# A change to a kernel

A Trainium2 kernel in raw Bass. Each change is traced through the code before it is run; then its result is given, and at the end why.

## The inputs

From the reference program:

~~~python
D_MODEL = 1024
BATCH = 1
SEQ = 512
DEPTH = 2
CHUNK = 64
GDN_HEADS = 8
GDN_DK = 128
GDN_DV = 128
GDN_CONV = 4
GDN_QK = GDN_HEADS * GDN_DK
GDN_V = GDN_HEADS * GDN_DV
GDN_IN = 2 * GDN_QK + 2 * GDN_V + 2 * GDN_HEADS
GDN_DT_MIN = 1e-3
GDN_DT_MAX = 1e-1
S5_GROUP = 16
S5_GROUPS = D_MODEL // S5_GROUP
S5_STATE = 64
S5_DT_MIN = 1e-3
S5_DT_MAX = 1e-1
D_FF = 11 * D_MODEL // 4
N_EXPERTS = 8
TOP_K = 2
D_FF_EXPERT = D_FF // 2
N_EVEN = (DEPTH + 1) // 2
N_ODD = DEPTH // 2
ALPHA = (2 * DEPTH) ** 0.25
BETA_INIT = (8 * DEPTH) ** -0.25
LN_EPS = 1e-5
NORM_EPS = 1e-6
HEAD_DIM = 64
A_HEADS = 6
A_NOPE = 64
A_ROPE = 32
A_V = 64
Q_LORA = 768
KV_LORA = 256
ROPE_THETA = 10000.0
B_HEADS = 6
DILATED_PATTERNS = ((128, 1), (512, 4), (2048, 16))
C_HEADS = 4
IDX_HEADS = 8
IDX_DIM = 64
TOPK_MAX = 256
Q_BLOCK = 128
A_WIDTH = A_HEADS * A_V
B_WIDTH = B_HEADS * HEAD_DIM
C_WIDTH = C_HEADS * HEAD_DIM
MIX_WIDTH = A_WIDTH + B_WIDTH + C_WIDTH
N_ALIBI = B_HEADS + C_HEADS
def setup_inputs(seed=0):
    out = dict(first_inputs(seed))
    for name, value in second_inputs(seed + 1).items():
        if name != "x":
            out[name + "_2"] = value
    return out
def setup_inputs(seed=0):
    import zlib
    import numpy as np
    out = dict(_drawn_inputs(seed))
    spreads = {}
    factors = {'gdn_norm_g': 6.693,
     's5_lam_re': 8.0,
     's5_lam_im': 3.652,
     's5_log_dt': 3.563,
     's5_b_re': 4.418,
     's5_b_im': 4.339,
     's5_c_re': 4.316,
     's5_c_im': 4.614,
     'moe_b_router': 8.0,
     'b_ada_2': 6.07,
     'q_norm_g_2': 8.0,
     'kv_norm_g_2': 8.0,
     'w_uk_2': 2.756}
    for name, (base, spread) in spreads.items():
        noise = np.random.default_rng([zlib.crc32(name.encode()), seed]).standard_normal(out[name].shape)
        drawn = base * np.exp(spread * noise) if base else spread * noise
        out[name] = jnp.asarray(drawn.astype(out[name].dtype))
    for name, factor in factors.items():
        out[name] = (out[name] * factor).astype(out[name].dtype)
    return out
~~~

## The kernel

This version passes the check below. Parts that the changes do not touch are left out, as marked.

~~~python
from contextlib import ExitStack
import numpy as np
import concourse.bass as bass
from concourse import mybir
F32 = mybir.dt.float32
F32R = mybir.dt.float32r
ALU = mybir.AluOpType
ACT = mybir.ActivationFunctionType
AX_X = mybir.AxisListType.X
P = 128
D = 1024
KD = D // P
S = 512
NT = S // P
BANK = 512
DEPTH = 2
ALPHA = (2 * DEPTH) ** 0.25
LN_EPS = 1e-5
NORM_EPS = 1e-6
HEADS = 8
# ... lines 21 to 26 stand in the diff
EXPERTS = 8
RING = 4
RING_COLS = 2048
UP_COLS = 256
class Weights:
    def __init__(self, ring, ring_r, loaded, used):
# ... lines 33 to 38 left out
    def plan(self, stage, sources):
        self.first[stage], self.size[stage] = len(self.tiles), len(sources)
        for src in sources:
            slot = len(self.tiles) % RING
            self.n_loads[slot] += 1
            self.tiles.append((src, slot, 16 * self.n_loads[slot]))
    def view(self, index, lo=False):
        src, slot, _ = self.tiles[index]
# ... lines 47 to 49 left out
        src, slot, _ = self.tiles[self.first[stage] + i]
        return [r[:, slot, 0:src.shape[1] * src.shape[2]] for r in (self.ring, self.ring_r)]
    def arrived(self, eng, stage, i):
        _, slot, ready = self.tiles[self.first[stage] + i]
# ... lines 54 to 62 left out
        src, slot, _ = self.tiles[index]
# ... lines 64 to 89 left out
        self.prog, self.name = prog, name
        self.loads, self.after = None, None
# ... lines 92 to 99 left out
    def counter(self, name):
        self.taken.append(self.free.pop(0))
        return self.taken[-1]
# ... lines 103 to 109 left out
        def _(sp):
            for s in self.prog.dirty:
                sp.sem_clear(s)
            if self.loads:
                self.loads(sp)
            self.prog.weights.fill(sp, self.name)
        self.block_ctx.__exit__(None, None, None)
        self.prog.dirty, self.prog.turn = self.taken, 1 - self.prog.turn
# ... lines 118 to 130 left out
class SplitTiles:
    QUARTERS = 4
    def __init__(self, prog, st, name, hi):
        self.nc, self.W, self.name, self.hi = prog.nc, prog.weights, name, hi
# ... lines 135 to 142 left out
    def split_hi(self, act, j):
        W = self.W
        if j >= self.size:
            return
        x, _ = W.flat(self.name, j)
# ... lines 148 to 150 left out
        for cs, _ in self.pieces(j):
            self.nc.scalar.activation(self.hi[:, j % 2, cs], x[:, cs], ACT.Copy).then_inc(self.hi_done, 1)
# ... lines 153 to 156 left out
        for cs, n in self.pieces(j):
# ... lines 158 to 182 left out
    def _(sp):
        for dst, src in pairs:
            sp.dma_start(dst, src).then_inc(landed, 16)
        sp.wait_ge(landed, 16 * len(pairs))
def project(prog, name, srcs, groups, hi=None, meanwhile=()):
    nc, W, ps = prog.nc, prog.weights, prog.ps
# ... lines 189 to 193 left out
    def result(i):
        _, _, width, tok, rows, _, _ = groups[i]
        return ps[rows, i % NB, :] if tok is None else ps[:, i % NB, 0:width]
    with Stage(prog, name) as st:
# ... lines 198 to 204 left out
        def _(pe):
            held, w = None, None
            for i, (tile, c, width, tok, rows, _, _) in enumerate(groups):
# ... lines 208 to 216 left out
                if tiles:
                    for k in range(k_tiles):
                        tiles.quarter(pe, tile, k // 2)
                        wk = [x[:, k, c:c + width] for x in w]
                        if tok is None:
                            pair = wk, [x[:, k, :] for x in srcs]
                            out = ps[:, i % NB, :]
                        else:
                            pair = [x[:, k, tok * P:(tok + 1) * P] for x in srcs], wk
# ... lines 226 to 249 left out
        def _(act):
            def copy_out(i, g):
                if by_act[i]:
                    act.wait_ge(product, i + 1)
                    nc.scalar.activation(g[5], result(i), g[6] or ACT.Copy).then_inc(act_copied, 1)
            in_turn(lambda j: tiles.split_hi(act, j), copy_out)
        @st.vector
        def _(dve):
            def copy_out(i, g):
                if not by_act[i]:
                    dve.wait_ge(product, i + 1)
                    nc.vector.tensor_copy(g[5], result(i)).then_inc(dve_copied, 1)
            in_turn(lambda j: tiles.split_lo(dve, j), copy_out)
def turn_split(prog, name, jobs, meanwhile=()):
    nc, ps = prog.nc, prog.ps
    with Stage(prog, name) as st:
# ... lines 266 to 269 left out
        def _(pe):
            for i, (sources, _, _) in enumerate(jobs):
                if i >= 8:
                    pe.wait_ge(lo_done, i - 7)
                for j, s in enumerate(sources):
                    m = nc.tensor.transpose(ps[:, i % 8, j * P:(j + 1) * P], s, prog.ident)
                m.then_inc(turned, 1)
        @st.scalar
        def _(act):
            for i, (_, hi, _) in enumerate(jobs):
                act.wait_ge(turned, i + 1)
                nc.scalar.activation(hi, ps[:, i % 8, :], ACT.Copy).then_inc(hi_done, 1)
        @st.vector
        def _(dve):
            for i, (_, hi, lo) in enumerate(jobs):
                dve.wait_ge(hi_done, i + 1)
                nc.vector.tensor_tensor(lo, ps[:, i % 8, :], hi.bitcast(F32), ALU.subtract).then_inc(lo_done, 1)
def transpose_stage(prog, name, jobs):
    nc, ps, ident = prog.nc, prog.ps, prog.ident
    with Stage(prog, name) as st:
# ... lines 290 to 293 left out
        def _(pe):
            for i, (sources, _) in enumerate(jobs):
                if i >= 8:
                    pe.wait_ge((act_copied, dve_copied)[i % 2], (i - 8) // 2 + 1)
                for j, s in enumerate(sources):
                    m = nc.tensor.transpose(ps[:, i % 8, j * P:(j + 1) * P], s, ident)
                m.then_inc(turned, 1)
# ... lines 301 to 305 left out
        def _(act):
            for i in range(0, len(jobs), 2):
                act.wait_ge(turned, i + 1)
                nc.scalar.activation(jobs[i][1], fit(jobs[i][1], out(i)), ACT.Copy).then_inc(act_copied, 1)
        @st.vector
        def _(dve):
            for i in range(1, len(jobs), 2):
                dve.wait_ge(turned, i + 1)
                nc.vector.tensor_copy(jobs[i][1], fit(jobs[i][1], out(i))).then_inc(dve_copied, 1)
def row_tiles(w):
    return [w[2 * q * P:(2 * q + 2) * P, :].rearrange("(k p) n -> p k n", p=P) for q in range(KD // 2)]
def down_project(prog, name, src, gate=None):
    nc, ps, W = prog.nc, prog.ps, prog.weights
# ... lines 319 to 338 left out
            def _(act):
                for j in range(KD // 2):
                    tiles.split_hi(act, j)
# ... lines 342 to 360 left out
def layer_norm(prog, name, gb_src, last=False, split=True, meanwhile=()):
    nc, ps, acc, x_tok = prog.nc, prog.ps, prog.acc, prog.x_tok
    with ExitStack() as own:
# ... lines 364 to 369 left out
        with Stage(prog, name) as st:
# ... lines 371 to 401 left out
            def _(dve):
# ... lines 403 to 414 left out
                for t in range(NT):
                    link(nc.vector.tensor_scalar(acc[:, t, :], acc[:, t, :], mv[:, t, 0:1], rs[:, t:t + 1],
                                                 ALU.subtract, ALU.mult))
                    nc.vector.tensor_tensor(acc[:, t, :], acc[:, t, :], gb[:, 0, :], ALU.mult).then_inc(normed, 1)
# ... lines 419 to 423 left out
            def _(pool):
                pool.wait_ge(landed, 16)
                for t in range(NT):
                    pool.wait_ge(normed, t + 1)
                    nc.gpsimd.tensor_tensor(x_tok[:, t, :], acc[:, t, :], gb[:, 1, :], ALU.add).then_inc(done, 1)
# ... lines 429 to 448 left out
def gdn_conv(prog, name, dests, taps, hi):
    nc, W, ps = prog.nc, prog.weights, prog.ps
    NF, PAD = len(dests), 3
    with ExitStack() as own:
        padded = prog.sbuf(name + "_padded", [P, 2, PAD + S], own)
        conv = prog.sbuf(name + "_conv", [P, 2, S], own)
        with Stage(prog, name) as st:
# ... lines 456 to 460 left out
            def _(pool):
                nc.gpsimd.memset(padded[:, :, 0:PAD], 0.0).then_inc(zeroed, 1)
# ... lines 463 to 476 left out
            def _(act):
# ... lines 478 to 482 left out
                for f in range(NF):
# ... lines 484 to 488 left out
                    nc.scalar.activation(padded[:, f % 2, PAD:PAD + S], ps[:, f % 4, :], ACT.Copy).then_inc(copied, 1)
# ... lines 490 to 514 left out
    nc, ps = prog.nc, prog.ps
# ... lines 516 to 527 left out
            def _(pool):
                for i in range(1, n, 2):
                    if i >= 2:
                        pool.wait_ge(summed, i - 1)
                    nc.gpsimd.tensor_tensor(sq[:, 1, :], tiles[i][0], tiles[i][0], ALU.mult).then_inc(squared[1], 1)
# ... lines 533 to 557 left out
            def _(dve):
                dve.wait_ge(rooted, 2)
                nc.vector.reciprocal(norm[0:ROWS, :], norm[0:ROWS, :]).then_inc(inverted, 1)
                for i, (x, _) in enumerate(tiles):
                    dve.wait_ge(spread, i + 1)
                    nc.vector.tensor_tensor(x, x, ps[:, 1 + i % 4, :], ALU.mult).then_inc(done, 1)
def gdn_gates(prog, name, ba, params, small):
    nc, ps = prog.nc, prog.ps
    g, beta, G, beG, kd, eL, t0, t1, neg_a = small
# ... lines 567 to 573 left out
    with Stage(prog, name) as st:
# ... lines 575 to 578 left out
        def _(act):
            nc.scalar.activation(beta, b, ACT.Sigmoid).then_inc(acted, 1)
            nc.scalar.activation(neg_a, a_log, ACT.Exp).then_inc(acted, 1)
            act.wait_ge(x_ready, 1)
            nc.scalar.activation(t1, t1, ACT.Exp, scale=-1.0).then_inc(acted, 1)
# ... lines 584 to 591 left out
        def _(dve):
# ... lines 593 to 603 left out
            nc.vector.tensor_tensor(flat(kd), ps[:, 1, 0:NCH * HEADS], flat(G), ALU.subtract).then_inc(diff, 1)
# ... lines 605 to 607 left out
        def _(pe):
            pe.wait_ge(g_ready, 1)
            nc.tensor.matmul(ps[:, 0, 0:NCH * HEADS], prog.tri, flat(g), start=True, stop=True).then_inc(sums, 1)
            nc.tensor.matmul(ps[:, 1, 0:NCH * HEADS], prog.ones, flat(g), start=True, stop=True).then_inc(sums, 1)
def gdn_decays(prog, name, h0, q, k, g, G, dec, att, am):
    nc, ps = prog.nc, prog.ps
    eg = prog.acc[:, 0:2, h0 * P:(h0 + HG) * P]
    with Stage(prog, name) as st:
        product = st.counter("product")
        shifted, decayed, masked = st.counter("shifted"), st.counter("decayed"), st.counter("masked")
        grown, scaled, weighted = st.counter("grown"), st.counter("scaled"), st.counter("weighted")
        @st.tensor
        def _(pe):
            for i in range(HG):
                b0 = 4 * (i % 2)
                if i >= 2:
                    pe.wait_ge(weighted, 2 * (i - 1))
                    pe.wait_ge(grown, i - 1)
                    pe.wait_ge(shifted, i - 1)
                for c in range(NCH):
                    m = nc.tensor.matmul(ps[:, b0, c * P:(c + 1) * P], bc(g[:, c, h0 + i:h0 + i + 1], [P, P]), prog.tri,
                                         start=True, stop=True)
                m.then_inc(product, 1)
                for j, other in ((1, k), (2, q)):
                    for c in range(NCH):
                        cs = slice(c * P, (c + 1) * P)
                        m = nc.tensor.matmul(ps[:, b0 + j, cs], k[:, h0 + i, cs], other[:, h0 + i, cs],
# ... lines 635 to 637 left out
        def _(dve):
            for i in range(HG):
                b0 = 4 * (i % 2)
                dve.wait_ge(product, 3 * i + 1)
                for c in range(NCH):
                    m = nc.vector.tensor_scalar(dec[:, i, c * P:(c + 1) * P], ps[:, b0, c * P:(c + 1) * P],
                                                G[:, c, h0 + i:h0 + i + 1], 0.0, ALU.subtract, ALU.min)
# ... lines 645 to 653 stand in the diff
                act.wait_ge(shifted, i + 1)
                nc.scalar.activation(dec[:, i, :], dec[:, i, :], ACT.Exp).then_inc(decayed, 1)
                if i >= 2:
                    act.wait_ge(scaled, i - 1)
                nc.scalar.activation(eg[:, i % 2, :], ps[:, 4 * (i % 2), :], ACT.Exp).then_inc(grown, 1)
        @st.gpsimd
        def _(pool):
            for i in range(HG):
                d = dec[:, i, :].rearrange("p (c n) -> p c n", n=P)
                pool.wait_ge(decayed, i + 1)
                nc.gpsimd.tensor_tensor(d, d, prog.tri.unsqueeze(1).to_broadcast([P, NCH, P]), ALU.mult
                                        ).then_inc(masked, 1)
                pool.wait_ge(grown, i + 1)
# ... lines 667 to 745 stand in the diff
    def heads(x):
        return x.rearrange("p (h n) -> p h n", n=P)
    with Stage(prog, name) as st:
        vb_ready, kb_ready = st.counter("vb_ready"), st.counter("kb_ready")
        u_ready, w_ready, u_copied, w_copied = (st.counter(x) for x in ("u_ready", "w_ready", "u_copied", "w_copied"))
        @st.vector
        def _(dve):
            for c in range(NCH):
                nc.vector.tensor_tensor(heads(vb[:, c, :]), heads(v_tok[:, c, hs]),
                                        beta[:, c, h0:h0 + HG].unsqueeze(2).to_broadcast([P, HG, P]),
                                        ALU.mult).then_inc(vb_ready, 1)
            for c in range(NCH):
                dve.wait_ge(u_ready, c + 1)
                nc.vector.tensor_copy(u[:, c, :], ps[:, c, :]).then_inc(u_copied, 1)
        @st.gpsimd
        def _(pool):
            for c in range(NCH):
                nc.gpsimd.tensor_tensor(heads(kb[:, c, :]), heads(k_tok[:, c, hs]),
                                        beG[:, c, h0:h0 + HG].unsqueeze(2).to_broadcast([P, HG, P]),
                                        ALU.mult).then_inc(kb_ready, 1)
            pool.wait_ge(kb_ready, NCH)
            for c in range(NCH):
                nc.gpsimd.tensor_tensor(heads(k_tok[:, c, hs]), heads(k_tok[:, c, hs]),
                                        kd[:, c, h0:h0 + HG].unsqueeze(2).to_broadcast([P, HG, P]), ALU.mult)
        @st.tensor
        def _(pe):
            for c in range(NCH):
                cs = slice(c * P, (c + 1) * P)
# ... lines 774 to 777 left out
                m.then_inc(u_ready, 1)
            pe.wait_ge(kb_ready, NCH)
# ... lines 780 to 786 left out
        def _(act):
            for i in range(HG):
                act.wait_ge(w_ready, i + 1)
                nc.scalar.activation(w_t[:, i, :], ps[:, 4 + i, :], ACT.Copy).then_inc(w_copied, 1)
def gdn_scan(prog, name, h0, q, att, k_tok, eL, u, w_t, state, out):
    nc, ps = prog.nc, prog.ps
    with Stage(prog, name) as st:
# ... lines 794 to 822 left out
        def _(dve):
            for c in range(NCH):
                if c == 0:
                    dve.sem_inc(v_new, 1)
                else:
                    dve.wait_ge(ws, c)
                    nc.vector.tensor_tensor(u[:, c, :], u[:, c, :], ps[:, 0, :], ALU.subtract).then_inc(v_new, 1)
# ... lines 830 to 843 left out
        def _(act):
            for c in range(NCH):
                act.wait_ge(o_ready, c + 1)
                nc.scalar.activation(out[:, c, h0 * P:(h0 + HG) * P], ps[:, 1 + c % 2, :], ACT.Copy
                                     ).then_inc(o_copied, 1)
def gdn_output_gate(prog, name, o, z, norm_g):
    nc = prog.nc
    with ExitStack() as own:
        sq = prog.sbuf(name + "_sq", [P, NT, D], own)
        ms = prog.sbuf(name + "_ms", [P, NT, HEADS], own)
        with Stage(prog, name) as st:
# ... lines 855 to 859 left out
            def _(act):
                for t in range(NT):
                    nc.scalar.activation(sq[:, t, :], o[:, t, :], ACT.Square).then_inc(squared, 1)
                act.wait_ge(summed, NT)
                nc.scalar.activation(ms[:, :, :], ms[:, :, :], ACT.Sqrt, scale=1.0 / P, bias=prog.eps_norm).then_inc(rooted, 1)
            @st.gpsimd
            def _(pool):
                for t in range(NT):
                    nc.gpsimd.tensor_tensor(heads(z[:, t, :]), heads(z[:, t, :]),
                                            norm_g.unsqueeze(1).to_broadcast([P, HEADS, P]), ALU.mult).then_inc(gained, 1)
            @st.vector
            def _(dve):
# ... lines 872 to 877 left out
                for t in range(NT):
                    link(nc.vector.tensor_tensor(heads(o[:, t, :]), heads(o[:, t, :]),
                                                 ms[:, t, :].unsqueeze(2).to_broadcast([P, HEADS, P]), ALU.mult))
                    dve.wait_ge(gained, t + 1)
                    nc.vector.tensor_tensor(o[:, t, :], o[:, t, :], z[:, t, :], ALU.mult)
def gdn_layer(prog, inp):
    turn_x = [([prog.x_tok[:, t, k * P:(k + 1) * P] for t in range(NT)], prog.x_hi[:, k, :], prog.x_lo[:, k, :])
              for k in range(KD)]
    w_in = inp["gdn_w_in"][0]
    with ExitStack() as own:
        def new(name, shape, c=own):
            return prog.sbuf(name, shape, c)
        small = new("gdn_small", [P, 9, NCH * HEADS])
# ... lines 891 to 898 stand in the diff
            with ExitStack() as early:
                v = new("gdn_v", [P, HEADS, S], early)
                taps = new("gdn_taps", [P, 96], early)
                ba = new("gdn_ba", [P, NT, 2 * HEADS], early)
# ... lines 903 to 910 stand in the diff
                        [(0, 0, 2 * HEADS, t, None, ba[:, t, :], None) for t in range(NT)], prog.split_scratch)
                gdn_norms(prog, "gdn_norms", q, k)
                gdn_gates(prog, "gdn_gates", ba, par, tabs)
                transpose_stage(prog, "gdn_turn", [([x[:, h, t * P:(t + 1) * P] for h in range(hh, hh + 4)],
                                                    y[:, t, hh * P:(hh + 4) * P])
                                                   for x, y in ((k, k_tok), (v, v_tok)) for t in range(NT) for hh in (0, 4)])
            for h0 in range(0, HEADS, HG):
                with ExitStack() as grp:
                    dec, att, am, inv, inv_t = (new(f"gdn_{n}{h0}", [P, HG, S], grp) for n in ("dec", "att", "am", "inv", "invt"))
                    gdn_decays(prog, f"gdn_decays{h0}", h0, q, k, g, G, dec, att, am)
                    gdn_inverse(prog, f"gdn_inverse{h0}", h0, beta, am, inv, inv_t, dec)
                    kb = prog.acc[:, :, h0 * P:(h0 + HG) * P]
                    gdn_uw(prog, f"gdn_uw{h0}", h0, k_tok, v_tok, beta, beG, kd, inv_t, inv, kb, dec, am)
                    gdn_scan(prog, f"gdn_scan{h0}", h0, q, att, k_tok, eL, dec, am, inv[:, 0, :], prog.acc)
# ... lines 925 to 929 left out
        gdn_output_gate(prog, "gdn_gate", prog.acc, z, par[:, 16:16 + P])
        turn_split(prog, "gdn_turn_o", [([prog.acc[:, t, kk * P:(kk + 1) * P] for t in range(NT)],
                                         prog.x_hi[:, kk, :], prog.x_lo[:, kk, :]) for kk in range(KD)])
        down_project(prog, "gdn_out", (prog.x_hi, prog.x_lo))
GROUPS, GC, GP = 64, 16, 64
# ... lines 935 to 951 left out
def s5_tables(prog, name, lanes, taus, pow_re, pow_im, bbar, b, a8, u_feat, u_blk, into):
    nc = prog.nc
    NTAU = STEP + 1
    with ExitStack() as own:
# ... lines 956 to 958 left out
        with Stage(prog, name) as st:
# ... lines 960 to 966 left out
            def _(act):
                nc.scalar.activation(dt, ldt, ACT.Exp).then_inc(acted, 1)
                act.wait_ge(to_act, 1)
                nc.scalar.activation(t, xr, ACT.Tanh, scale=0.5).then_inc(acted, 1)
                nc.scalar.activation(mag, mag, ACT.Exp).then_inc(acted, 1)
                act.wait_ge(to_act, 2)
                nc.scalar.activation(half, xi, ACT.Sin, scale=0.5).then_inc(acted, 1)
# ... lines 974 to 976 left out
            def _(dve):
# ... lines 978 to 984 left out
                tt(mag, xr.unsqueeze(1).to_broadcast(rep), tau, ALU.mult).then_inc(to_act, 1)
# ... lines 986 to 1028 left out
            def _(pool):
                pool.wait_ge(bbar_ready, 1)
                imaginary_powers(prog, nc.gpsimd, 1, linker(pool, pool_link), bbar, pow_re, pow_im, into[1], BACK[:6])
            @st.sync
            def _(sp):
                sp.dma_start(prog.u_dram.rearrange("f p n -> p f n"), u_feat[:, :].rearrange("p f i j -> p f (i j)")
                             ).then_inc(stored, 16)
                sp.wait_ge(stored, 16)
                src = prog.u_dram.rearrange("f (g c) (i j) -> i c (f g) j", c=GC, j=NJ)
                for i in range(STEP):
                    sp.dma_start(u_blk[i * GC:(i + 1) * GC, :, :], src[i]).then_inc(landed, 16)
                sp.wait_ge(landed, 16 * STEP)
# ... lines 1041 to 1044 left out
    for tau, at in taus:
# ... lines 1046 to 1051 left out
    for tau, at in taus:
# ... lines 1053 to 1057 left out
    nc, ps, W = prog.nc, prog.ps, prog.weights
    with ExitStack() as own:
        def new(name, shape, c=own):
            return prog.sbuf(name, shape, c)
# ... lines 1062 to 1101 left out
                    def _(act):
                        for n in range(0, 8, 2):
                            act.wait_ge(product, n + 1)
                            nc.scalar.activation(e_all[:, :, n // 4, 8 * (n % 4):8 * (n % 4) + 8].rearrange("p j q -> p q j"),
                                                 ps[:, n, :].rearrange("p (q j) -> p q j", j=NJ), ACT.Copy)
                    @st.vector
                    def _(dve):
                        for n in range(1, 8, 2):
                            dve.wait_ge(product, n + 1)
                            nc.vector.tensor_copy(e_all[:, :, n // 4, 8 * (n % 4):8 * (n % 4) + 8].rearrange("p j q -> p q j"),
                                                  ps[:, n, :].rearrange("p (q j) -> p q j", j=NJ))
# ... lines 1113 to 1119 left out
    nc, W, ps = prog.nc, prog.weights, prog.ps
# ... lines 1121 to 1156 left out
        def _(pool):
            pool.wait_ge(negated, 2)
            imaginary_powers(prog, nc.gpsimd, 1, linker(pool, pool_link), c, pw[:, 0], pw[:, 1],
                             q_im[:, :, :, :].rearrange("p q i c -> p i q c"), taus)
        @st.scalar
        def _(act):
            nc.scalar.activation(silu_c, silu_c, ACT.Silu).then_inc(activated, 1)
# ... lines 1164 to 1177 left out
def s5_outputs(prog, name, bbar, q_re, q_im, u_blk, h_all, spare):
    nc, ps = prog.nc, prog.ps
# ... lines 1180 to 1187 left out
    with Stage(prog, name) as st:
        zeroed, lag_ready, lag_copied = st.counter("zeroed"), st.counter("lag_ready"), st.counter("lag_copied")
        placed = [st.counter(f"placed_{b}") for b in range(2)]
        y_ready, y_copied = st.counter("y_ready"), st.counter("y_copied")
        @st.vector
        def _(dve):
            nc.vector.memset(mix, 0.0).then_inc(zeroed, 1)
            for s in range(NS):
                dve.wait_ge(lag_ready, s + 1)
                if s >= 2:
                    dve.wait_ge(placed[s % 2], 16 * STEP * (s // 2))
# ... lines 1199 to 1203 left out
        def _(sp):
            sp.wait_ge(zeroed, 1)
            for s in range(NS):
# ... lines 1207 to 1209 left out
                for i in range(STEP):
                    n = (STEP - i) * GC
                    sp.dma_start(mix[i * GC:(i + 1) * GC, s % 2, :, i * GC:], lag[0:GC, s % 2, :, 0:n]
                                 ).then_inc(placed[s % 2], 16)
        @st.tensor
        def _(pe):
            def lags(s):
                if s >= 2:
                    pe.wait_ge(lag_copied, s - 1)
                for g in range(GSTEP):
                    q, gp = divmod(s * GSTEP + g, 2)
                    rows = slice(gp * GP, (gp + 1) * GP)
# ... lines 1222 to 1225 left out
            def outs(s):
                pe.wait_ge(placed[s % 2], 16 * STEP * (s // 2 + 1))
                if s >= 2:
                    pe.wait_ge(y_copied, s - 1)
                for g in range(GSTEP):
                    q, gp = divmod(s * GSTEP + g, 2)
                    rows = slice(gp * GP, (gp + 1) * GP)
# ... lines 1233 to 1243 left out
        def _(act):
            for s in range(NS):
                act.wait_ge(y_ready, s + 1)
                for gp in range(2):
                    rows = slice(gp * GP, (gp + 1) * GP)
# ... lines 1249 to 1253 left out
    nc, ps, W = prog.nc, prog.ps, prog.weights
# ... lines 1255 to 1264 left out
            def _(pe):
                for n, (qb, ih) in enumerate(jobs):
                    for i in range(4):
                        m = nc.tensor.transpose(ps[:, n, i * P:(i + 1) * P], y[:, 4 * ih + i, qb * P:(qb + 1) * P], prog.ident)
                    m.then_inc(turned, 1)
# ... lines 1270 to 1289 left out
            def _(act):
                for n, f in enumerate(features):
                    act.wait_ge(skipped, 4 * (n // 2 + 1))
                    nc.scalar.activation(hid[:, f, :].rearrange("p (j i) -> p i j", i=STEP), y_feat[:, f], ACT.Gelu
                                         ).then_inc(activated, 1)
                    act.wait_ge(activated, n + 1)
                    nc.scalar.activation(prog.x_hi[:, f, :], hid[:, f, :], ACT.Copy).then_inc(hi_done, 1)
# ... lines 1297 to 1349 left out
CHUNKS = [(c, min(c + UP_COLS, FF_PART)) for c in range(0, FF_PART, UP_COLS)]
# ... lines 1351 to 1364 left out
class PartStream:
    def __init__(self, prog, st, parts, w1, w3, w2, hi, lo):
        self.prog, self.parts, self.w = prog, parts, (w1, w3, w2)
# ... lines 1368 to 1380 left out
    def load(self, sp, e, j):
        w1, w3, w2 = self.w
        if j < N_UP:
            c0, c1 = CHUNKS[j // 2]
# ... lines 1385 to 1390 left out
    def loads(self, sp):
        for j in range(RAW):
            self.load(sp, 0, j)
        def part(here, after, values, count):
# ... lines 1395 to 1418 left out
def dense_parts(prog, st, buf, parts, w1, w3, w2, gates):
    nc, ps = prog.nc, prog.ps
    x_hi, x_lo = prog.x_hi, prog.x_lo
    hid_hi, hid_lo, sig, prod, hi, lo = buf
# ... lines 1423 to 1523 left out
def sparse_parts(prog, st, buf, w1, w3, w2, gates, place, iota, iota_landed):
    nc, ps = prog.nc, prog.ps
    xy_hi, xy_lo, hid_hi, hid_lo, sig, prod, hi, lo, pick, put, ident_r = buf
# ... lines 1527 to 1536 left out
    def pair(c):
# ... lines 1538 to 1694 left out
    def new(n, shape, dt=F32R):
        return own.enter_context(prog.nc.sbuf_tensor(f"{name}_{n}", shape, dt))
# ... lines 1697 to 1713 left out
        def new(n, shape, dt=F32R):
            return own.enter_context(prog.nc.sbuf_tensor(f"{name}_{n}", shape, dt))
# ... lines 1716 to 1743 left out
    nc, ps = prog.nc, prog.ps
# ... lines 1745 to 1816 left out
            def _(act):
                act.wait_ge(neg_ready, 1)
                for t in range(NT):
                    nc.scalar.activation(e[:, t, :], logit[:, t, 0:EXPERTS], ACT.Exp, bias=neg[:, t:t + 1]).then_inc(exped, 1)
# ... lines 1821 to 1827 left out
A_HEADS, A_NOPE, A_ROPE, A_V = 6, 64, 32, 64
Q_LORA, KV_LORA = 768, 256
B_HEADS, C_HEADS, HD = 6, 4, 64
IDX_HEADS, IDX_DIM = 8, 64
# ... lines 1832 to 1877 left out
def modulation(prog, name, l, gate, meanwhile):
    nc, ps, mods = prog.nc, prog.ps, prog.mods
    with Stage(prog, name) as st:
# ... lines 1881 to 1883 left out
        def _(act):
            for k in range(KD):
                act.wait_ge(modulated, k + 1)
                nc.scalar.activation(prog.x_lo[:, k, :], prog.x_feat[:, k, :], ACT.Copy).then_inc(hi_done, 1)
            for h in range(2):
                act.wait_ge(spread, h + 1)
                nc.scalar.activation(gate[:, h * BANK:(h + 1) * BANK], ps[:, h, :], ACT.Copy)
        @st.tensor
        def _(pe):
            for n in range(KD):
                m = nc.tensor.matmul(ps[:, n // 4, (n % 4) * P:(n % 4 + 1) * P],
                                     bc(mods[:, l, 2 * KD + n:2 * KD + n + 1], [P, P]), prog.ident, start=True, stop=True)
                if n % 4 == 3:
                    m.then_inc(spread, 1)
# ... lines 1898 to 1908 left out
    nc, ps = prog.nc, prog.ps
# ... lines 1910 to 1916 left out
        def _(pool):
            for k in range(1, KD, 2):
                if k >= 2:
                    pool.wait_ge(summed, k - 1)
                nc.gpsimd.tensor_tensor(sq[:, 1, :], c_all[:, k, :], c_all[:, k, :], ALU.mult).then_inc(squared[1], 1)
        @st.tensor
        def _(pe):
            for k in range(KD):
                pe.wait_ge(squared[k % 2], k // 2 + 1)
                nc.tensor.matmul(ps[:, int(k >= nq), :], prog.ones, sq[:, k % 2, :], start=k in (0, nq),
                                 stop=k in (nq - 1, KD - 1)).then_inc(summed, 1)
# ... lines 1928 to 1954 left out
        at, self.scores = NT * S, {}
# ... lines 1956 to 1970 left out
def index_scores(prog, name, qi, ki, wi, causal, scores, rope, qa, ka):
    nc, ps = prog.nc, prog.ps
    tmp, relu = (prog.scratch[:, i * 2 * S:(i + 1) * 2 * S].rearrange("p (a n) -> p a n", a=2) for i in range(2))
    rows = slice(A_NOPE, A_NOPE + A_ROPE)
# ... lines 1975 to 1978 left out
    PER = len(units) // len(xs)
    with Stage(prog, name) as st:
# ... lines 1981 to 1984 left out
        def _(pe):
            for n, (t, i) in enumerate(units):
                r, at = divmod(n, PER)
                if at == 0 and r < len(xs):
                    if r >= 2:
                        pe.wait_ge(sined, r - 1)
                    nc.tensor.matmul(ps[rows, SCORE_BANKS + r % 2, :], rot, xs[r], start=True, stop=True).then_inc(turned, 1)
# ... lines 1992 to 1997 left out
        def _(act):
            for n, (t, i) in enumerate(units):
# ... lines 2000 to 2002 left out
                nc.scalar.activation(relu[:, n % 2, 0:(t + 1) * P], ps[:, n % SCORE_BANKS, 0:(t + 1) * P], ACT.Relu,
                                     scale=IDX_DIM ** -0.5).then_inc(relued, 1)
# ... lines 2005 to 2008 left out
        def _(pool):
            for r, x in enumerate(xs):
                pool.wait_ge(turned, r + 1)
                nc.gpsimd.tensor_tensor(x, x, cos, ALU.mult).then_inc(cosined, 1)
        @st.vector
        def _(dve):
            def rotate(r):
# ... lines 2016 to 2018 left out
                nc.vector.tensor_tensor(tmp[rows, r % 2, :], ps[rows, SCORE_BANKS + r % 2, :], sin, ALU.mult).then_inc(sined, 1)
                dve.wait_ge(sined, r + 1)
                dve.wait_ge(cosined, r + 1)
                nc.vector.tensor_tensor(xs[r], xs[r], tmp[rows, r % 2, :], ALU.add).then_inc(rotated, 1)
            linker(dve, link_sem)(nc.vector.tensor_scalar(wi[:, :, :], wi[:, :, :], IDX_HEADS ** -0.5, None, ALU.mult))
            for n, (t, i) in enumerate(units):
# ... lines 2025 to 2032 left out
                r, at = divmod(n, PER)
# ... lines 2034 to 2036 left out
def attend(prog, name, heads, bias, bias_src, choice, gate, y):
    nc, ps = prog.nc, prog.ps
# ... lines 2039 to 2043 left out
    with ExitStack() as own:
# ... lines 2045 to 2047 left out
        with Stage(prog, name) as st:
            s_ready, s_read, neg_ready, p_ready, pt_ready, pt_copied, o_ready, o_read, link_sem, p_read = (
# ... lines 2050 to 2053 left out
            def _(sp):
                for landed, (a, b) in zip(bias_landed, BIAS_PARTS):
                    sp.dma_start(bias[:, a:b, :], bias_src[:, a:b, :]).then_inc(landed, 16)
# ... lines 2057 to 2059 left out
            def _(pe):
# ... lines 2061 to 2067 left out
                def turn(u):
                    pe.wait_ge(p_ready, u + 1)
# ... lines 2070 to 2093 left out
            def _(dve):
                link = linker(dve, link_sem)
                def read_scores(u):
                    h, t = units[u]
                    w, scale, selected = keys(u), heads[h][3], heads[h][5]
# ... lines 2099 to 2117 left out
                    nc.vector.tensor_scalar(neg, mx, -scale, None, ALU.mult).then_inc(neg_ready, 1)
                def output(u):
                    h, t = units[u]
                    den, inv = small[:, u % 4, 2:3], small[:, u % 4, 3:4]
                    cs = slice(h * HD, (h + 1) * HD)
                    dve.wait_ge(p_ready, u + 1)
# ... lines 2124 to 2137 left out
            def _(act):
                for step in range(U + 1):
                    if step < U:
# ... lines 2141 to 2143 left out
                        nc.scalar.activation(x, x, ACT.Exp, bias=small[:, u % 4, 1:2], scale=heads[units[u][0]][3],
                                             accum_out=small[:, u % 4, 2:3]).then_inc(p_ready, 1)
# ... lines 2146 to 2152 left out
def attention_layer(prog, inp, l, last):
    def new(name, shape, c):
        return prog.sbuf(f"{name}_{l}", shape, c)
    with ExitStack() as own:
        mod_gate = new("mod_gate", [P, D], own)
        with ExitStack() as heads_ctx:
# ... lines 2159 to 2165 left out
            with ExitStack() as early:
# ... lines 2167 to 2172 left out
                for i, (part, at, c0, c1) in enumerate(in_columns()):
# ... lines 2174 to 2176 left out
                    elif part == "kr":
                        rows = slice(A_NOPE, A_NOPE + A_ROPE)
                        groups.append((i, 0, P, None, rows, ka[rows, 0, :], None))
                    elif part == "ki":
                        for c, r in ((0, IDX_DIM), (IDX_DIM, 0)):
                            rows = slice(r, r + IDX_DIM)
# ... lines 2183 to 2197 left out
            with ExitStack() as late:
# ... lines 2199 to 2203 left out
                full = slice(0, A_NOPE + A_ROPE)
                heads = [(cols(qa, full, h), cols(ka, full, h), vals(va, h), A_SCALE, 0, False) for h in range(A_HEADS)]
                for q, k, v, n, b0, s in ((qb, kb, vb, B_HEADS, 1, False), (qc, kc, vc, C_HEADS, 1 + B_HEADS, True)):
                    for h in range(n):
                        rows = slice((h % 2) * HD, (h % 2 + 1) * HD)
# ... lines 2209 to 2219 left out
    prog.mods = prog.sbuf("mods", [P, DEPTH, 3 * KD])[:, :, :]
    prog.ada_par = prog.sbuf("ada_par", [P, DEPTH, 4 * KD])[:, :, :]
    prog.ada_junk = prog.sbuf("ada_junk", [P, P])[:, :]
# ... lines 2223 to 2225 left out
    prog.iota_in = inp["iota"]
    for l in range(DEPTH):
        plan_attention(W, inp, l)
    prog.u_dram = prog.nc.dram_tensor("u_turn", (KD, P, S), F32).ap()
# ... lines 2230 to 2251 left out
    arr["lat_g"] = np.stack([np.concatenate([feat(f["q_norm_g_2"][l]), feat(f["kv_norm_g_2"][l])], axis=1)
                             for l in range(DEPTH)])
    arr["bias"], arr["rope"] = attention_constants()
def constants():
    i = np.arange(P)
    ident = np.eye(P)
# ... lines 2258 to 2267 stand in the diff
def build(nc, inp, out):
    with ExitStack() as ctx:
        prog = Program(nc, ctx)
        prog.out = out
        prog.ps = ctx.enter_context(nc.psum_tensor("ps", [P, 8, BANK], F32))
        def twins(name, shape):
# ... lines 2274 to 2279 left out
        W = prog.weights = Weights(ring, ring_r, loaded, used)
        prog.x_tok = prog.sbuf("x_tok", [P, NT, D])
        (prog.x_feat, prog.x_hi), (prog.x_free, prog.x_lo) = (
            (a[:, :, :], b[:, :, :]) for a, b in (twins(n, [P, KD, S]) for n in ("x_feat", "x_free")))
        prog.acc, acc_r = twins("acc", [P, NT, D])
        prog.split_scratch = acc_r[:, :, :].rearrange("p t n -> p (t n)").rearrange("p (a n) -> p a n", a=2)
        prog.scratch = prog.acc[:, :, :].rearrange("p t n -> p (t n)")
        cst = prog.sbuf("cst", [P, 3 * P])
        prog.ident, prog.ones, prog.tri = (cst[:, i * P:(i + 1) * P] for i in range(3))
        eps = prog.sbuf("eps", [P, 2])
        prog.eps_norm, prog.eps_qk = eps[:, 0:1], eps[:, 1:2]
# ... lines 2291 to 2300 left out
        with Stage(prog, "setup") as st:
            landed, eps_set = st.counter("landed"), st.counter("eps_set")
            @st.sync
            def _(sp):
                sp.dma_start(prog.x_tok[:, :, :], inp["x"][0].rearrange("(t p) n -> p t n", p=P)).then_inc(landed, 16)
                sp.dma_start(cst[:, :], inp["cst"][:, 0:3 * P]).then_inc(landed, 16)
                sp.wait_ge(landed, 32)
            @st.gpsimd
            def _(pool):
                nc.gpsimd.memset(eps[:, 0:1], NORM_EPS)
                nc.gpsimd.memset(eps[:, 1:2], NORM_EPS * P)
# ... lines 2312 to 2337 left out
    inp = {n[3:]: nc.dram_tensor(n, a.shape, F32, kind="ExternalInput").ap() for n, a in arrays.items()}
# ... lines 2339 to 2342 left out
~~~

## The check

Each version is built for the chip and then run in the instruction-level simulator with its race detector on. The run must end, and the outputs must be finite and agree with the reference within bounds. A version can fail by a data race, a semaphore race, a deadlock, NaN or inf, wrong values, a read of memory that it has not written, or a refusal by the build. The simulator fills memory that was never written with NaN and refuses most reads of bytes that still belong to an earlier tile.

## Change 1, to the kernel above

~~~diff
--- before.py
+++ after.py
@@ -21,6 +21,7 @@
 CH = 128
 NCH = S // CH
 LEVELS = 7
+HB = CH // 2
 HG = 4
 FF_PART = 1408
 FT = FF_PART // P
@@ -645,9 +646,15 @@
                 m.then_inc(shifted, 1)
                 dve.wait_ge(masked, i + 1)
                 dve.wait_ge(product, 3 * i + 3)
-                for out, j in ((am, 1), (att, 2)):
-                    nc.vector.tensor_tensor(out[:, i, :], ps[:, b0 + j, :], dec[:, i, :], ALU.mult
-                                            ).then_inc(weighted, 1)
+                def corner(x, r0, c0):
+                    return x[r0:r0 + HB].rearrange("p (c n) -> p c n", n=P)[:, :, c0:c0 + HB]
+                def packed(at):
+                    return am[:, i, at * NCH * HB:(at + 1) * NCH * HB].rearrange("p (c n) -> p c n", n=HB)
+                for at, r0, c0 in ((0, 0, 0), (0, HB, HB), (1, 0, HB)):
+                    m = nc.vector.tensor_tensor(packed(at)[r0:r0 + HB], corner(ps[:, b0 + 1, :], r0, c0),
+                                                corner(dec[:, i, :], r0, c0), ALU.mult)
+                m.then_inc(weighted, 1)
+                nc.vector.tensor_tensor(att[:, i, :], ps[:, b0 + 2, :], dec[:, i, :], ALU.mult).then_inc(weighted, 1)
         @st.scalar
         def _(act):
             for i in range(HG):
@@ -667,79 +674,113 @@
                 pool.wait_ge(product, 3 * i + 3)
                 nc.gpsimd.tensor_tensor(q[:, h0 + i, :], q[:, h0 + i, :], eg[:, i % 2, :], ALU.mult
                                         ).then_inc(scaled, 1)
-def gdn_inverse(prog, name, h0, beta, am, inv, inv_t, prod):
+def gdn_inverse(prog, name, h0, beta, am, pair, inv_t, prod):
     nc, ps = prog.nc, prog.ps
-    N = LEVELS * HG
+    DEEP = LEVELS - 1
+    N = DEEP * HG
+    W = NCH * HB
+    low, high = slice(0, HB), slice(HB, P)
     def blocks(x):
-        return x.rearrange("p (c n) -> p c n", n=P)
-    part = prog.acc[:, 0:2, h0 * P:(h0 + HG) * P]
+        return x.rearrange("p (c n) -> p c n", n=HB)
+    def cut_of(c):
+        return slice(c * HB, (c + 1) * HB)
+    part = prog.acc[:, 0:2, h0 * P:h0 * P + W]
+    eye = prog.level_masks[:, DEEP, :]
     with Stage(prog, name) as st:
-        start, cut = st.counter("start"), st.counter("cut")
+        start, cut, cleared = st.counter("start"), st.counter("cut"), st.counter("cleared")
         u_ready, u_copied = st.counter("u_ready"), st.counter("u_copied")
         p_ready, updated = st.counter("p_ready"), st.counter("updated")
+        corner_ready, placed = st.counter("corner_ready"), st.counter("placed")
         @st.gpsimd
         def _(pool):
             for n in range(N):
                 level, i = divmod(n, HG)
                 if n >= 2:
                     pool.wait_ge(u_ready, n - 1)
-                nc.gpsimd.tensor_tensor(blocks(part[:, n % 2, :]), blocks(am[:, i, :]),
-                                        prog.level_masks[:, level, :].unsqueeze(1).to_broadcast([P, NCH, P]),
+                nc.gpsimd.tensor_tensor(blocks(part[:, n % 2, :]), blocks(am[:, i, 0:W]),
+                                        prog.level_masks[:, level, :].unsqueeze(1).to_broadcast([P, NCH, HB]),
                                         ALU.mult).then_inc(cut, 1)
+                if n == 1:
+                    nc.gpsimd.memset(inv_t[:, :, :], 0.0).then_inc(cleared, 1)
         @st.tensor
         def _(pe):
-            def chunks():
-                return [slice(c * P, (c + 1) * P) for c in range(NCH)]
             def u(n):
                 i = n % HG
                 pe.wait_ge(cut, n + 1)
                 pe.wait_ge(start, HG)
                 if n >= HG:
-                    pe.wait_ge(updated, 2 * (n - HG + 1))
-                for cs in chunks():
-                    m = nc.tensor.matmul(ps[:, i, cs], part[:, n % 2, cs], inv[:, i, cs], start=True, stop=True)
+                    pe.wait_ge(updated, n - HG + 1)
+                for c in range(NCH):
+                    for rows in (low, high):
+                        m = nc.tensor.matmul(ps[rows, i, cut_of(c)], part[rows, n % 2, cut_of(c)],
+                                             pair[rows, i, cut_of(c)], start=True, stop=True)
                 m.then_inc(u_ready, 1)
             def p(n):
-                i, b = n % HG, 4 + 2 * (n % 2)
+                i = n % HG
                 pe.wait_ge(u_copied, n + 1)
-                if n >= 2:
-                    pe.wait_ge(updated, 2 * (n - 1))
-                for cs in chunks():
-                    m = nc.tensor.matmul(ps[:, b, cs], inv_t[:, i, cs], prod[:, i, cs], start=True, stop=True)
+                if n >= HG:
+                    pe.wait_ge(updated, n - HG + 1)
+                for c in range(NCH):
+                    for rows in (low, high):
+                        x, t = prod[rows, i, cut_of(c)], pair[rows, i, cut_of(NCH + c)]
+                        nc.tensor.matmul(ps[rows, HG + i, cut_of(c)], t, x, start=True, stop=True)
+                        m = nc.tensor.matmul(ps[rows, HG + i, cut_of(NCH + c)], x, t, start=True, stop=True)
                 m.then_inc(p_ready, 1)
-                for cs in chunks():
-                    m = nc.tensor.matmul(ps[:, b + 1, cs], prod[:, i, cs], inv_t[:, i, cs], start=True, stop=True)
-                m.then_inc(p_ready, 1)
-            for level in range(LEVELS):
+            for level in range(DEEP):
                 for i in range(HG):
                     u(level * HG + i)
                 for i in range(HG):
                     p(level * HG + i)
+            for i in range(HG):
+                pe.wait_ge(updated, N - HG + i + 1)
+                for c in range(NCH):
+                    m = nc.tensor.matmul(ps[high, i, cut_of(c)], am[low, i, cut_of(NCH + c)], pair[low, i, cut_of(c)],
+                                         start=True, stop=True)
+                m.then_inc(u_ready, 1)
+            for i in range(HG):
+                pe.wait_ge(u_copied, N + i + 1)
+                for c in range(NCH):
+                    m = nc.tensor.matmul(ps[low, HG + i, cut_of(c)], prod[high, i, cut_of(c)],
+                                         pair[high, i, cut_of(NCH + c)], start=True, stop=True)
+                m.then_inc(corner_ready, 1)
         @st.vector
         def _(dve):
             for i in range(HG):
-                for x in (inv, inv_t):
-                    m = nc.vector.tensor_copy(blocks(x[:, i, :]), prog.ident.unsqueeze(1).to_broadcast([P, NCH, P]))
+                m = nc.vector.tensor_copy(blocks(pair[:, i, :]), eye.unsqueeze(1).to_broadcast([P, 2 * NCH, HB]))
                 m.then_inc(start, 1)
-            for level in range(LEVELS):
+            def scaled(n, rows):
+                i = n % HG
+                dve.wait_ge(u_ready, n + 1)
+                if n >= HG:
+                    dve.wait_ge(p_ready, n - HG + 1)
+                scale = beta[rows, :, h0 + i:h0 + i + 1].to_broadcast([rows.stop - rows.start, NCH, HB])
+                nc.vector.tensor_tensor(blocks(prod[rows, i, 0:W]), blocks(ps[rows, i, 0:W]), scale, ALU.mult
+                                        ).then_inc(u_copied, 1)
+            for level in range(DEEP):
+                for i in range(HG):
+                    scaled(level * HG + i, slice(0, P))
                 for i in range(HG):
                     n = level * HG + i
-                    dve.wait_ge(u_ready, n + 1)
-                    if n >= HG:
-                        dve.wait_ge(u_copied, n - HG + 1)
-                    scale = beta[:, :, h0 + i:h0 + i + 1].to_broadcast([P, NCH, P])
-                    nc.vector.tensor_tensor(blocks(prod[:, i, :]), blocks(ps[:, i, :]), scale, ALU.mult
-                                            ).then_inc(u_copied, 1)
-                for i in range(HG):
-                    n = level * HG + i
-                    b = 4 + 2 * (n % 2)
                     dve.wait_ge(start, HG)
                     if n >= HG:
-                        dve.wait_ge(updated, 2 * (n - HG + 1))
-                    dve.wait_ge(p_ready, 2 * n + 2)
-                    nc.vector.tensor_tensor(inv[:, i, :], inv[:, i, :], ps[:, b, :], ALU.subtract).then_inc(updated, 1)
-                    nc.vector.tensor_tensor(inv_t[:, i, :], inv_t[:, i, :], ps[:, b + 1, :], ALU.subtract
-                                            ).then_inc(updated, 1)
+                        dve.wait_ge(updated, n - HG + 1)
+                    dve.wait_ge(p_ready, n + 1)
+                    nc.vector.tensor_tensor(pair[:, i, :], pair[:, i, :], ps[:, HG + i, :], ALU.subtract).then_inc(updated, 1)
+            for i in range(HG):
+                scaled(N + i, high)
+        @st.scalar
+        def _(act):
+            def full(i, rows):
+                return inv_t[rows, i, :].rearrange("p (c n) -> p c n", n=P)
+            act.wait_ge(cleared, 1)
+            for i in range(HG):
+                act.wait_ge(updated, N - HG + i + 1)
+                for rows in (low, high):
+                    nc.scalar.activation(full(i, rows)[:, :, rows], blocks(pair[rows, i, W:2 * W]), ACT.Copy).then_inc(placed, 1)
+            for i in range(HG):
+                act.wait_ge(corner_ready, i + 1)
+                nc.scalar.activation(full(i, low)[:, :, high], blocks(ps[low, HG + i, 0:W]), ACT.Copy, scale=-1.0
+                                     ).then_inc(placed, 1)
 def gdn_uw(prog, name, h0, k_tok, v_tok, beta, beG, kd, inv_t, vb, kb, u, w_t):
     nc, ps = prog.nc, prog.ps
     hs = slice(h0 * P, (h0 + HG) * P)
@@ -891,8 +932,8 @@
         tabs = [small[:, i, :].rearrange("p (c h) -> p c h", h=HEADS) for i in range(8)] + [small[:, 8, 0:HEADS]]
         g, beta, G, beG, kd, eL = tabs[:6]
         par = new("gdn_par", [P, 16 + P])
-        masks = new("gdn_masks", [P, LEVELS * P])
-        prog.level_masks = masks[:, :].rearrange("p (l n) -> p l n", n=P)
+        masks = new("gdn_masks", [P, LEVELS * HB])
+        prog.level_masks = masks[:, :].rearrange("p (l n) -> p l n", n=HB)
         with ExitStack() as mid:
             q, k = new("gdn_q", [P, HEADS, S], mid), new("gdn_k", [P, HEADS, S], mid)
             k_tok, v_tok = new("gdn_ktok", [P, NT, D], mid), new("gdn_vtok", [P, NT, D], mid)
@@ -903,8 +944,8 @@
                 pick_row = new("gdn_pick_row", [P, PICK_ROW], early)
                 prog.pick_row = pick_row[:, :]
                 turn_split(prog, "setup_turn", turn_x, [(taps[:, :], inp["gdn_taps"]), (par[:, :], inp["gdn_par"]),
-                                                        (masks[:, :], inp["cst"][:, 3 * P:(3 + LEVELS) * P]),
-                                                        (pick_row[:, :], inp["cst"][:, (3 + LEVELS) * P:])])
+                                                        (masks[:, :], inp["cst"][:, 3 * P:3 * P + LEVELS * HB]),
+                                                        (pick_row[:, :], inp["cst"][:, 3 * P + LEVELS * HB:])])
                 gdn_conv(prog, "gdn_conv", [x[:, h, :] for x in (q, k, v) for h in range(HEADS)], taps,
                          prog.split_scratch)
                 project(prog, "gdn_ba", [prog.x_hi, prog.x_lo],
@@ -2258,10 +2299,11 @@
     ones = np.ones((P, P))
     tri = (i[:, None] <= i[None, :]) * 1.0
     levels = []
-    for level in range(LEVELS):
+    s, c = i[:, None] % HB, i[None, 0:HB]
+    for level in range(LEVELS - 1):
         b = 1 << level
-        s, c = i[:, None], i[None, :]
         levels.append((s // (2 * b) == c // (2 * b)) & (s % (2 * b) < b) & (c % (2 * b) >= b))
+    levels.append(s == c)
     pick_row = np.zeros((P, PICK_ROW))
     pick_row[:, PICK_ROW // 2] = 1.0
     return np.concatenate([ident, ones, tri] + [m * 1.0 for m in levels] + [pick_row], axis=1).astype(np.float32)
~~~

### Trace

**1. The hunks in order.**
- Constants: `HB = 64`.
- `gdn_decays`, DVE: the full `am` product becomes three 64-row products into a packed layout. `att` keeps its product. `weighted` and PSUM banks `b0+1`, `b0+2` are touched.
- `gdn_inverse`: six levels instead of seven on 64x64 diagonal blocks. `pair` holds inverse and transpose in 512 columns, and `part` has 256 columns. New counters are `cleared`, `corner_ready` and `placed`. Banks 0-3 hold u and 4-7 hold p. A corner phase and a scalar-engine block are added.
- `gdn_layer`: masks shrink to `[P, 7*64]`, with matching DMA slices.
- `constants()`: masks become 128x64, with an identity last.

**2. Packed `am`.** For `(0,0,0)`, partitions 0-63 and block columns 0-63 go to `am[0:64, i, 0:256]`. For `(0,HB,HB)`, partitions 64-127 and columns 64-127 go to `am[64:128, i, 0:256]`. For `(1,0,HB)`, partitions 0-63 and columns 64-127 go to `am[0:64, i, 256:512]`. Each view is [64, 4, 64], so shapes agree. `am[64:128, i, 256:512]` stays unwritten. Is it read? The pool reads `am[:, i, 0:W]` with W=256, and the corner reads `am[low, i, cut_of(NCH + c)]`. Neither reaches it. `gdn_uw` receives `am` as `w_t` and writes `w_t[:, i, :]` whole from `ps[:, 4 + i, :]`. No unwritten byte is met.

**3. `weighted`.** Each i still makes two increments: one on the third small product, one on `att`. The tensor engine waits `2 * (i - 1)`: for i=2 that is 2, both increments of i=0, which frees banks 1 and 2. The first two small products carry no increment, but the Trainium skill's PSUM page states the VectorE queue is strict FIFO, and the third product stands behind them. For i=3 the value is 4. Closed. One input is PSUM and one SBUF, starting in the same quadrant, and the output is fp32 in SBUF.

**4. Masks.** `i[:, None] % HB` gives [128,1] and `i[None, 0:HB]` gives [1,64], hence 128x64. Levels 0-5 have b=1..32, and at b=32 `s // 64 == c // 64` is always 0==0, so the two 32-halves join. Index 6 is `s == c`, the `eye` at `DEEP`=6. The tensor columns are 384 + 7*64 = 832, then the pick row; both DMA slices use that split, and `cst` itself still takes 0:384. Any omitted user of the old offset cannot be checked.

**5. Algebra inside a block.** `part` is the cut of A transposed, so u = A_cut * inv in [t, s]. `scaled` multiplies row t by beta, giving X. Then `matmul(.., t, x)` with t = inv transposed gives inv*X for columns 0-255. `matmul(.., x, t)` gives X^T*inv^T for columns 256-511. The single subtraction `pair - ps[:, HG + i, :]` updates both halves. All 512 columns on 128 partitions are written by 4 chunks x 2 row halves x 2 matmuls.

**6. Counts in the levels.** N=24.
- n=0: `cut`>=1, `start`>=4 (four increments, one per i); u to bank 0; `u_ready`=1.
- `scaled(0)` sets `u_copied`=1. `p(0)` writes bank 4, `p_ready`=1. Update needs `p_ready`>=1, `updated`=1.
- n=4: `u(4)` waits `updated`>=1. That update follows `scaled(0)` in DVE order, so bank 0 is free and `pair[:,0]` new.
- `scaled(4)` waits `p_ready`>=1, so `prod[:,0]` is no longer read. `p(0)` itself waited for `u_copied`>=1, which also orders the DVE rewrite.
- n=13: u needs `updated`>=10; p the same, bank 5.
- n=23: `updated`>=20, pool `u_ready`>=22.

The pool writes `part[n % 2]` after `u_ready`>=n-1, so u(n-2) is over. The engines form no cycle: four u, four scaled, four p, four updates per level.

**7. PSUM use by row halves.** Low matmuls read partitions 0-63 and write 0-63; high ones do the same at 64-127. The pair shares a bank from different row tiles. Could this collide? The PSUM page of the Trainium skill measures the error for two row tiles in one bank x quadrant; here quadrants 0-1 and 2-3 are disjoint. AWS's quoted wording is stricter, forbidding different row tiles in one bank at the same time, so some doubt remains. `start=True` clears only bits of the quadrants written, and no group accumulates, so finished data survive.

**8. Corner phase, first half.** For i=0, `updated`>=21 is update 20, the last for head 0. `lhsT = am[low, packed 1]` is [s low, t high] and the rhs is inv11, so the output A21*inv11 belongs on high partitions, where `ps[high, i]` puts it. K=64 at row 0 and M=64 at column 64 are 32-aligned. Bank 0's last reader, `scaled(20)`, precedes update 20 on DVE. The diagonal left in packed 0 is excluded by the masks; packed 1 has s<t everywhere, as required.

**9. Corner phase, second half.** `scaled(24, high)` waits `u_ready`>=25 and `p_ready`>=21. Increments 25-28 come from the corner loop, after all 24 `p_ready`, so both are reachable. Beta is taken on rows 64-127, width 64. `u_copied`>=25 then releases `prod[high]^T * pair[high, inv_t]` = (L21*inv11)^T * inv22^T on low partitions of bank 4. Its last reader was update 20, before `scaled(24)`. At i=3 the values are 28 and 24. With `scale=-1.0` this is the upper-right block of the inverse's transpose. The row tile differs from earlier writes in that bank, but those were finished behind the waits.

**10. Who fills `inv_t`?** The pool memset after n=1 covers all 2048 columns, then `cleared`=1. ACT waits for it before its first write. It copies `pair[rows, i, 256:512]` to diagonal corners after `updated`>=21+i, then the negated corner. The lower-left corner keeps zero, correct for an upper-triangular transpose. DVE no longer writes `inv_t`. No memset can overtake a copy.

**11. Bank overlap with ACT.** ACT reads bank 4+i after `corner_ready`>=i+1, while the tensor engine goes on to 4+i+1 and DVE reads banks 0-3. No common bank at one time. `pair` is then read by ACT and the tensor engine only; `gdn_uw` overwrites it as `vb` in the next stage. `placed` has no wait; the stage end (`block_ctx.__exit__`) has to order it, and the rest of Stage is left out.

**12. Remaining items.** `part` is acc columns h0*128 to +256. At h0=4 that is 512-767, clear of the first group's output in columns 0-511. Nine counters are fewer than the ten or more that `attend` takes. Masks shrink, so space falls. `scaled(rows)` uses `rows.stop - rows.start`, 128 or 64, matching its views.

**13. Weighing.** No failing access was found. The riskiest new access is the corner write into `ps[low, HG + i]` and its copy into `inv_t`. It is closed by `pe.wait_ge(u_copied, N + i + 1)`, `act.wait_ge(corner_ready, i + 1)` and `act.wait_ge(cleared, 1)`. Residual risk lies in the shared bank of step 7 and in unseen users of `cst`. The forecast is that the version passes.

Verdict before the run: it passes the check (chance of passing: 86 in 100).

### Result

The version passed the check. It also gave the right result on a Trainium2 chip.

## Why change 1 passed

A near version failed with a data race:

~~~text
RaceCondition: Serialization hazard (Pool instruction with Q7 core 4 writing SBUF partitions 64-79 then Pool instruction with Q7 core 0 writing SBUF partitions 64-79): the earlier instruction is Pool instruction #48 and engine Pool is only synchronized with Pool instructions through #46 when the current instruction issues; two Q7 cores both reading, or both writing, the same 16 SBUF partitions at the same time can corrupt data and hang the Pool engine (seen on trn2 hardware). Make the Pool engine wait for the earlier instruction's completion before it issues the current one.
Earlier instruction:
[cut]
~~~

From that version to this one:

~~~diff
--- before.py
+++ after.py
@@ -701,7 +701,6 @@
                                         prog.level_masks[:, level, :].unsqueeze(1).to_broadcast([P, NCH, HB]),
                                         ALU.mult).then_inc(cut, 1)
-            for i in range(HG):
-                m = nc.gpsimd.memset(inv_t[high, i, :].rearrange("p (c n) -> p c n", n=P)[:, :, low], 0.0)
-            m.then_inc(cleared, 1)
+                if n == 1:
+                    nc.gpsimd.memset(inv_t[:, :, :], 0.0).then_inc(cleared, 1)
         @st.tensor
         def _(pe):
@@ -774,4 +773,5 @@
             def full(i, rows):
                 return inv_t[rows, i, :].rearrange("p (c n) -> p c n", n=P)
+            act.wait_ge(cleared, 1)
             for i in range(HG):
                 act.wait_ge(updated, N - HG + i + 1)
~~~

The change adds a Pool `memset` of `inv_t` among the `part` cuts, and that is where it could most easily have broken.

In the near version the memsets stood after the loop and wrote `inv_t[high, i, :]`, starting at partition 64, so Q7 core 0 served partitions 64-79. The cuts start at partition 0, where core 4 serves those partitions. The last loop wait, `pool.wait_ge(u_ready, n - 1)` at n=23, is for 22 and proves only the cuts through n=21. Cuts 22 and 23 could still be running. The message says the same: Pool instruction #48 is the earlier one and Pool is synchronized through #46. Likely #48 is cut 23 and the later instruction is the first memset. The rule comes from the message: two Q7 cores must not both write, or both read, the same 16 partitions at once, whatever the bytes.

Here `nc.gpsimd.memset(inv_t[:, :, :], 0.0)` starts at partition 0, like every cut, so core 4 serves 64-79 in both and no wait is needed for it. The full memset now also covers the corners that ACT fills. `act.wait_ge(cleared, 1)` orders that overlap.

The trace in hindsight. Steps 8 to 10 follow the corner data correctly, and step 10 names `act.wait_ge(cleared, 1)`. The recount agrees: N=24, `updated`>=21 for head 0, `u_ready` 25 to 28 in the corner phase, 832 columns, nine counters.

The gap is in step 10, which asks only who fills `inv_t`. No step compares the start partition of the new Pool instruction with its Pool neighbours, the point on which the near version failed.

The simulator pass clears step 7's shared bank for the checker, and the right chip result supports it for that run. The clean build and run also answer the doubt of steps 4 and 13 about other users of `cst`. Step 11 left the stage end to omitted lines.

To carry over. When such a write is widened to a full tile, check the wait of every engine that writes inside it.
